# A change to a kernel

A Trainium2 kernel in raw Bass. Each change is traced through the code before it is run; then its result is given, and at the end why.

## The inputs

From the reference program:

~~~python
D_MODEL = 1024
BATCH = 1
SEQ = 256
DEPTH = 1
GRID_W = 64
CTX_LEN = 256
MIX_DIM = D_MODEL
ATT_DIM = MIX_DIM // 2
CONV_DIM = MIX_DIM - ATT_DIM
HEAD_DIM = 64
N_HEADS = ATT_DIM // HEAD_DIM
NA_ROWS = 8
NA_COLS = 16
CONV_WIDTH = 31
D_FF = 4 * D_MODEL
IN_PROJ_DIM = 3 * ATT_DIM + 2 * CONV_DIM
N_MOD = 6
ROPE_BASE = 10000.0
EPS = 1e-6
A_HEADS = 8
B_HEADS = 8
IDX_HEADS = 8
IDX_DIM = 64
DILATED_PATTERNS = ((128, 1), (512, 4), (2048, 16))
TOPK_MAX = 256
D_A = A_HEADS * HEAD_DIM
D_B = B_HEADS * HEAD_DIM
D_FF_2 = ((8 * D_MODEL + 767) // 768) * 256
ROPE_THETA = 10000.0
RMS_EPS = 1e-6
BLOCK = 128
ATTN_SCALE = HEAD_DIM ** -0.5
IDX_SCALE = (IDX_DIM ** -0.5) * (IDX_HEADS ** -0.5)
IN_SPLITS = (D_A, D_A, D_A, D_B, HEAD_DIM, HEAD_DIM, IDX_HEADS * IDX_DIM, IDX_DIM, IDX_HEADS, D_MODEL, D_MODEL)
IN_OFFSETS = tuple(int(o) for o in np.cumsum(IN_SPLITS)[:-1])
D_IN = int(sum(IN_SPLITS))
_drawn_inputs = setup_inputs
def setup_inputs(seed=0):
    out = dict(first_inputs(seed))
    for name, value in second_inputs(seed + 1).items():
        if name != "x":
            out[name + "_2"] = value
    return out
def setup_inputs(seed=0):
    import zlib
    import numpy as np
    out = dict(_drawn_inputs(seed))
    spreads = {}
    factors = {'norm1_g': 8.0,
     'norm2_g': 3.726,
     'dw_bias': 6.118,
     'conv_ln_g': 7.318,
     'conv_ln_b': 8.0,
     'rpb': 5.531,
     'norm_mix_2': 3.421,
     'norm_ffn_2': 4.065,
     'norm_final_2': 2.88}
    for name, (base, spread) in spreads.items():
        noise = np.random.default_rng([zlib.crc32(name.encode()), seed]).standard_normal(out[name].shape)
        drawn = base * np.exp(spread * noise) if base else spread * noise
        out[name] = __import__('jax').numpy.asarray(drawn.astype(out[name].dtype))
    for name, factor in factors.items():
        out[name] = (out[name] * factor).astype(out[name].dtype)
    return out
~~~

## The kernel

This version passes the check below. Parts that the changes do not touch are left out, as marked.

~~~python
import numpy as np
import concourse.bass as bass
from concourse import mybir
from contextlib import ExitStack
F32 = mybir.dt.float32
F32R = mybir.dt.float32r
ALU = mybir.AluOpType
ACT = mybir.ActivationFunctionType
AX = mybir.AxisListType
D = 1024
T = 256
NH = 8
# ... lines 13 to 18 left out
RH = 4
BASE = 16512
class Mem:
    def __init__(self, nc, ctx):
        def at(name, off_kb, shape, dt=F32):
            return nc.alloc_sbuf_tensor_at(name, shape, dt, offset=BASE + int(off_kb * KB))
        self.W32 = [at(f"W32_{i}", 8 * i, [128, 2048]) for i in range(RW)]
        self.WH = [at(f"WH_{i}", 32 + 8 * i, [128, 2048], F32R) for i in range(RH)]
        self.WL = [at(f"WL_{i}", 64 + 8 * i, [128, 2048], F32R) for i in range(RH)]
# ... lines 28 to 34 left out
        self.rope2 = at("rope2", o + 12, [128, 2, 2, 64])
        self.ident = at("ident", o + 13, [128, 128])
        self.ones = at("ones", o + 13.5, [128, 128])
# ... lines 38 to 53 left out
        self.AH = M("AH", 16, [128, 8, 256], F32R)
        self.AL = M("AL", 24, [128, 8, 256], F32R)
        self.CH = M("CH", 32, [128, 8, 256], F32R)
        self.CL = M("CL", 40, [128, 8, 256], F32R)
        self.csp = M("csp", 85, [128, 8, 32])
# ... lines 59 to 66 left out
        self.VC = M("VC", 64, [128, 2, 512])
# ... lines 68 to 71 left out
        self.hp = M("hp", 76, [128, 4, 288])
# ... lines 73 to 76 left out
        self.qrT = M("qrT", 32, [128, 4, 256])
        self.qT = M("qT", 36, [128, 4, 256])
        self.kT = M("kT", 40, [128, 4, 256])
        self.kcT = M("kcT", 44, [128, 4, 256])
# ... lines 81 to 91 left out
        self.raw = [M(f"raw{i}", 32 + 4 * i, [128, 2, 512]) for i in range(2)]
        self.rr = [M(f"rr{i}", 40 + 4 * i, [128, 2, 512]) for i in range(2)]
# ... lines 94 to 97 left out
        self.va = M("va", 64, [128, 2, 512])
# ... lines 99 to 102 left out
        self.Ob = M("Ob", 74, [128, 2, 512])
# ... lines 104 to 110 left out
        self.ga = M("ga", 32, [128, 2, D])
        self.gb = M("gb", 40, [128, 2, D])
        self.YH = [M(f"YH{i}", 56 - 8 * i, [128, 4, 256], F32R) for i in range(2)]
        self.YL = [M(f"YL{i}", 60 - 8 * i, [128, 4, 256], F32R) for i in range(2)]
        self.mrg = M("mrg", 0, [128, 2, D])
        self.mt = [M(f"mt{i}", 64 + 2 * i, [128, 512]) for i in range(2)]
        self.hT = self.S2[:, :].rearrange("p (k t) -> p k t", k=8)
        self.bank = [ctx.enter_context(nc.psum_tensor(f"bank{i}", [128, 512], F32)) for i in range(8)]
        self.turn_bank = {}
        v = self.vec
        self.n1, self.n2, self.b1, self.b2 = v[:, 0:8], v[:, 8:16], v[:, 16:32], v[:, 32:48]
        self.dw = v[:, 48:172].rearrange("p (c j) -> p c j", c=4)
# ... lines 123 to 132 stand in the diff
out_mm o1_turned o1_hi o1_lo res1 nscale_dve nscale_act n_turned n_dve n_act kn
m1_mm m2_mm mlp_act hid_turned hid_hi hid_lo btw
# ... lines 135 to 140 left out
class Waits:
    def __init__(self, engine):
        self.engine = engine
        self.done = {}
    def wait_ge(self, sem, value):
        if self.done.get(sem.name, 0) < value:
# ... lines 147 to 154 stand in the diff
M2_AT = {ct: 4 * i + 4 for i, ct in enumerate(M2_ORDER)}
GU_ORDER = [(0, 0), (1, 0), (0, 1), (1, 1)] + [(c, tb) for c in range(2, 11) for tb in range(2)]
GU_AT = {ct: 2 * i + 2 for i, ct in enumerate(GU_ORDER)}
DN_ORDER = [(c, tb) for c in range(9) for tb in range(2)] + [(9, 0), (10, 0), (9, 1), (10, 1)]
# ... lines 159 to 223 stand in the diff
        unit.landed = (S[f"l_w{u % RW}"], landed[u % RW])
        unit.read = unit.free
# ... lines 226 to 234 stand in the diff
    w = Waits(e)
    def load(n):
        unit = units[n]
        if n >= RW:
            old = units[n - RW]
            w.wait_ge(old.read[0], old.read[1])
        v = m.W32[n % RW][:, 0:unit.nk * unit.wid].rearrange("p (k n) -> p k n", k=unit.nk)
        for c0, cw, src in unit.pieces:
            e.dma_start(v[:, :, c0:c0 + cw], src).then_inc(S[f"l_w{n % RW}"], 16)
# ... lines 244 to 248 left out
    for tb in range(2):
        for n in range(2):
            e.wait_ge(S["y_out"], 2 * tb + n + 1)
# ... lines 252 to 267 stand in the diff
        e.tensor_tensor(m.stat[:, 40 + i:41 + i], m.stat[:, 24 + i:25 + i], m.stat[:, 94:95],
                        ALU.pow).then_inc(S["rstd"], 1)
# ... lines 270 to 286 left out
    e.memset(m.hp[:, :, 0:15], 0.0).then_inc(S["hp_zero"], 1)
    e.memset(m.hp[:, :, 271:288], 0.0).then_inc(S["hp_zero"], 1)
# ... lines 289 to 293 left out
    power(5)
    w.wait_ge(S["res1"], 8)
# ... lines 296 to 318 stand in the diff
    bank = m.bank
    free = [[] for _ in range(8)]
    turns = {"n": 0}
    def take(b):
        for sem, value in free[b]:
            w.wait_ge(sem, value)
        free[b] = []
    def frees(b, *pairs):
        free[b] = [(S[sem], value) for sem, value in pairs]
    def turn_bank(sem):
# ... lines 329 to 331 left out
        m.turn_bank[sem, turns[sem]] = b
# ... lines 333 to 341 left out
    def part(unit, H, L, k0, tb, bk, first, last, sem, ready, c0=0, cw=512):
        wh = m.WH[unit.n % RH][:, 0:unit.nk * unit.wid].rearrange("p (k n) -> p k n", k=unit.nk)
        wl = m.WL[unit.n % RH][:, 0:unit.nk * unit.wid].rearrange("p (k n) -> p k n", k=unit.nk)
        po = bank[bk][:, 0:cw]
        if first:
            take(bk)
        for k in range(unit.nk):
            sem_x, value = ready(k0 + k)
            w.wait_ge(S[sem_x], value)
            w.wait_ge(unit.lo[0], unit.lo[1] + k // (unit.nk // 2) + 1)
            hs = H[:, k0 + k, tb * 128:tb * 128 + 128]
            ls = L[:, k0 + k, tb * 128:tb * 128 + 128]
            e.matmul(po, hs, wh[:, k, c0:c0 + cw], start=first and k == 0, stop=False)
            e.matmul(po, hs, wl[:, k, c0:c0 + cw], start=False, stop=False)
            ins = e.matmul(po, ls, wh[:, k, c0:c0 + cw], start=False, stop=last and k == unit.nk - 1)
        ins.then_inc(S[sem], 1)
    def product(us, H, L, tb, bk, sem, ready, cw=512):
        for i, unit in enumerate(us):
# ... lines 360 to 374 left out
    def mod_first(h):
        for i in range(2):
            mod_unit(by[f"sh{h}"][i], 4 * i, 4, "ada1_mm")
        frees(4, ("rows1_dve", h + 1))
# ... lines 379 to 384 stand in the diff
            w.wait_ge(S[done], h + 1)
            for j in range(4):
                ins = e.matmul(bank[b][:, c0 + 2 * j:c0 + 2 * j + 2], rows[:, j * 128:j * 128 + 128], m.comb,
                               start=True, stop=True)
            ins.then_inc(S["rows1_turned"], 1)
        frees(b, ("mod1", 6 * h + 2))
    def x_ready(k):
        return "kx", k // 2 + 1
    def x_turn(i):
# ... lines 394 to 409 stand in the diff
        part(by["b"][1], m.AH, m.AL, 4, tb, 2 + tb, False, True, "b_mm", x_ready)
# ... lines 411 to 426 left out
    for tb in range(2):
        product(by["k"], m.CH, m.CL, tb, tb, "k_mm", c_ready)
        frees(tb, ("kc_out", tb + 1))
    for tb in range(2):
        product(by["q"], m.AH, m.AL, tb, 2 + tb, "q_mm", x_ready)
        frees(2 + tb, ("q_out", tb + 1))
    def qk_turn(src, i, done):
# ... lines 434 to 440 stand in the diff
    product(by["v"], m.AH, m.AL, 0, 0, "v_mm", x_ready)
    qk_turn(m.KC, 0, "kc_out")
    qk_turn(m.Q, 1, "q_out")
    product(by["v"], m.AH, m.AL, 1, 1, "v_mm", x_ready)
    for tb in range(2):
        frees(tb, ("v_out", tb + 1))
    qk_turn(m.KR, 2, "kr")
    qk_turn(m.QR, 3, "qr")
    def scores1(n):
# ... lines 450 to 457 stand in the diff
                 start=True, stop=True).then_inc(S["scores1"], 1)
# ... lines 459 to 464 left out
        h, tb = n // 2, n % 2
# ... lines 466 to 475 left out
    def mod_second(step):
        i, half = step // 2, step % 2
# ... lines 478 to 482 left out
    def mod_second_tail(i):
        rows = m.rows2[i % 2]
        b = turn_bank("rows2_turned")
        w.wait_ge(S["rows2"], i + 1)
        if i < 4:
            for j in range(4):
                ins = e.matmul(bank[b][:, 2 * j:2 * j + 2], rows[:, j * 128:j * 128 + 128], m.comb, start=True, stop=True)
        else:
            ins = e.matmul(bank[b][:, :], m.comb[:, 0:1].to_broadcast([128, 128]), rows[:, :], start=True, stop=True)
        ins.then_inc(S["rows2_turned"], 1)
        frees(b, ("mod2", i + 1))
# ... lines 494 to 518 left out
    def out1(i, tb):
        k0, n = ((4, 0), (4, 1), (0, 0), (0, 1))[i]
# ... lines 521 to 533 left out
    for tb in range(2):
# ... lines 535 to 544 left out
    def up1(c, tb, bk=None):
        bk = 4 + tb if bk is None else bk
# ... lines 547 to 554 left out
    def down1(c, tb, first, last, between=None):
# ... lines 556 to 572 left out
        for tb in range(2):
            down1(c - 1, tb, c == 1, False)
        for tb in range(2):
# ... lines 576 to 592 left out
    for tb in range(2):
        frees(4 + tb, ("p2_out", tb + 1))
        frees(2 + tb, ("p2_out", tb + 3))
    for tb in range(2):
# ... lines 597 to 618 left out
    for tb in range(2):
# ... lines 620 to 622 left out
    for tb in range(2):
        for i, unit in enumerate(by["ka"]):
# ... lines 625 to 629 left out
    for tb in range(2):
# ... lines 631 to 633 left out
    def gate(step):
        i, tb, half = step // 4, step // 2 % 2, step % 2
# ... lines 636 to 667 left out
    def y_turn(src, out, done):
        for tb in range(2):
            w.wait_ge(S[out], tb + 1)
            b = turn(four(src[:, tb, :]), done + "_turned")
            frees(b, (done + "_lo", tb + 1))
    step = 0
    gate(0)
    for a in range(2):
# ... lines 676 to 690 left out
# ... lines 691 to 717 stand in the diff
    out2(2, 1)
    out2(3, 1)
    def up2(c, tb, bk=None):
        bk = 4 + tb if bk is None else bk
# ... lines 722 to 741 left out
        for tb in range(2):
            down2(c - 1, tb, c == 1, False)
        for tb in range(2):
# ... lines 745 to 759 left out
# ... lines 760 to 766 stand in the diff
            unit = mine[split["n"]]
            split["n"] += 1
            w.wait_ge(unit.landed[0], unit.landed[1])
            if unit.before:
                w.wait_ge(unit.before.free[0], unit.before.free[1])
            half = unit.nk // 2 * unit.wid
            for p in range(2):
                c = slice(p * half, (p + 1) * half)
                e.activation(m.WH[unit.n % RH][:, c], m.W32[unit.w32][:, c], ACT.Copy).then_inc(S["w_hi"], 1)
    def copy(o, i, sem, scale=1.0):
        e.activation(o, i, ACT.Copy, scale=scale).then_inc(S[sem], 1)
    def square(i, src, junk, scale=1.0 / 32):
        e.activation(junk, src, ACT.Square, scale=scale, accum_out=m.stat[:, i:i + 1]).then_inc(S["sq_sum"], 1)
    def from_bank(sem, value, o, b, cols, done, scale=1.0):
        w.wait_ge(S[sem], value)
        copy(o, bank[b][:, cols], done, scale)
# ... lines 783 to 792 left out
    def two(hT, i):
        return hT[:, 2 * i:2 * i + 2, :].rearrange("p a b -> p (a b)")
# ... lines 795 to 799 left out
    for tb in range(2):
# ... lines 801 to 816 left out
    for tb in range(2):
        square(2 + tb, m.XC[:, tb, :], m.XC2[:, tb, :])
    hi()
    for tb in range(2):
# ... lines 821 to 829 left out
    for j in range(2):
        w.wait_ge(S["u_turned"], j + 1)
        copy(m.hp[:, 2 * j:2 * j + 2, 15:271], bank[m.turn_bank["u_turned", j + 1]][:, :].rearrange("p (j n) -> p j n", j=2), "hp")
    w.wait_ge(S["c_hat"], 2)
    for tb in range(2):
        from_bank("k_mm", 2 + 2 * tb, m.Kt[:, tb, :], 4 + tb, slice(0, 512), "k_out")
    for tb in range(2):
        from_bank("k_mm", 6 + 2 * tb, m.KC[:, tb, :], tb, slice(0, 512), "kc_out")
# ... lines 838 to 852 stand in the diff
# ... lines 853 to 880 left out
        if n == 13:
            w.wait_ge(S["conv_act"], 6)
            w.wait_ge(S["v_mm"], 8)
            copy(m.AH[:, 4:8, :].rearrange("p a b -> p (a b)"), m.cacc[:, :, :].rearrange("p a b -> p (a b)"), "conv_act")
        if PT1_AT[n][0] == "pt1_act":
            w.wait_ge(S["p1_turned"], n + 1)
# ... lines 887 to 893 stand in the diff
        b = m.turn_bank[turned, value]
        copy(H[:, k0:k0 + nj, tb * 128:tb * 128 + 128], bank[b][:, 0:nj * 128].rearrange("p (j n) -> p j n", j=nj), done)
    def norm_squares(i, res, values, tb):
        for n in range(2):
            w.wait_ge(S[res], values[n])
# ... lines 899 to 903 left out
    def norm_features(call, tb, A, B):
        ts = slice(tb * 128, tb * 128 + 128)
        b = m.turn_bank["n_turned", 2 * call + 2]
        w.wait_ge(S["n_turned"], 2 * call + 2)
        for j in range(4):
            e.activation(m.hT[:, 4 + j, ts], bank[b][:, j * 128:j * 128 + 128], ACT.Identity,
                         bias=B[:, 4 + j:5 + j] if B is not None else 0.0, scale=A[:, 4 + j:5 + j]).then_inc(S["n_act"], 1)
        w.wait_ge(S["n_act"], 5 * call + 4)
        copy(m.AH[:, 4:8, ts], m.hT[:, 4:8, ts], "n_act")
    for tb in range(2):
# ... lines 914 to 929 left out
    def relu_sq(c, tb, bk=None):
        bk = 4 + tb if bk is None else bk
# ... lines 932 to 957 left out
    for tb in range(2):
# ... lines 959 to 961 left out
        for tb in range(2):
# ... lines 963 to 965 left out
        for tb in range(2):
# ... lines 967 to 974 left out
    def between(tb):
        i = 8 + 4 * tb
        for n in range(2):
            for j in range(2):
                w.wait_ge(S["btw"], 10 * tb + 3 * n + 2 + j)
                square(i + 2 * n + j, m.X[:, tb, 512 * n:512 * n + 512], m.S1[:, tb, 512 * n:512 * n + 512])
        w.wait_ge(S["btw"], 10 * tb + 9)
        copy(m.S1[:, tb, 512:1024], m.X[:, tb, 512:1024], "nscale_act", m.stat[:, 56 + 3 * tb:57 + 3 * tb])
    between(0)
    hi(2)
    w.wait_ge(S["m1_mm"], 32)
    norm_features(2, 0, m.mix, None)
    hi()
    between(1)
    hi()
    norm_features(3, 1, m.mix, None)
    hi(3)
    w.wait_ge(S["m2_mm"], 64)
    for tb in range(2):
        from_bank("qi_mm", 2 + 2 * tb, m.raw[0][:, tb, :], 4 + tb, slice(0, 512), "p2_out")
    for tb in range(2):
        from_bank("s_mm", 2 + 2 * tb, m.small[:, tb, :], 2 + tb, slice(0, 200), "p2_out")
    hi(2)
    for tb in range(2):
# ... lines 999 to 1008 left out
    for tb in range(2):
# ... lines 1010 to 1025 left out
    for tb in range(2):
# ... lines 1027 to 1029 left out
    for tb in range(2):
# ... lines 1031 to 1034 left out
    def gate_out(i):
        dst = (m.ga if i < 4 else m.gb)[:, i % 2, 512 * (i // 2 % 2):512 * (i // 2 % 2) + 512]
        from_bank("g_mm", 2 * i + 2, dst, 4 + i % 2, slice(0, 512), "g_out")
    w.wait_ge(S["p2_turned"], 10)
    for g in range(16):
# ... lines 1040 to 1042 left out
        for tb in range(2):
# ... lines 1044 to 1047 left out
                w.wait_ge(S["pr2_turned"], g - 1)
# ... lines 1049 to 1059 stand in the diff
                w.wait_ge(S["pv2"], g - 2)
            copy(m.PT2[h % 3][:, :], bank[m.turn_bank["pr2_turned", g + 1]][:, 0:384], "pt2_act")
# ... lines 1062 to 1064 left out
    def sigmoid(t):
        v = t[:, :, :].rearrange("p a b -> p (a b)")
# ... lines 1067 to 1073 stand in the diff
    hi(2)
# ... lines 1075 to 1081 stand in the diff
    norm_scale(4, 0, 10)
    hi()
    w.wait_ge(S["out2_mm"], 4)
# ... lines 1085 to 1092 left out
    def silu_gate(c, tb, bk=None):
        bk = 4 + tb if bk is None else bk
# ... lines 1095 to 1114 left out
    for tb in range(2):
# ... lines 1116 to 1122 left out
        for tb in range(2):
# ... lines 1124 to 1127 left out
    for tb in range(2):
        hid_hi2(10, tb)
    for tb in range(2):
# ... lines 1131 to 1134 left out
def vector_program(e, m, S, units, by):
# ... lines 1136 to 1142 stand in the diff
        for _ in range(count):
            unit = mine[split["n"]]
            split["n"] += 1
            half = unit.nk // 2 * unit.wid
            for p in range(2):
# ... lines 1148 to 1154 stand in the diff
        e.tensor_scalar(o, a, scalar, None, ALU.mult).then_inc(S[sem], 1)
# ... lines 1156 to 1165 left out
    def two(t, i):
        return t[:, 2 * i:2 * i + 2, :].rearrange("p a b -> p (a b)")
# ... lines 1168 to 1177 left out
        for c0, k in ((8, kc), (0, ks)):
# ... lines 1179 to 1204 left out
    e.tensor_copy(m.csp[:, :, 0:2], m.cs[:, :].rearrange("p (k r) -> p k r", r=2)).then_inc(S["csp"], 1)
    for tb in range(2):
# ... lines 1207 to 1226 left out
    for tb in range(2):
# ... lines 1228 to 1230 left out
    for tb in range(2):
# ... lines 1232 to 1243 left out
    conv = {"n": 0}
    def taps(count):
        for _ in range(count):
            n = conv["n"]
            if n == 124:
                return
            conv["n"] += 1
            j, c = n // 4, n % 4
            src = m.hp[:, c, j:j + 256]
            if j == 0:
                w.wait_ge(S["hp"], 2)
                w.wait_ge(S["hp_zero"], 2)
                w.wait_ge(S["u"], 2)
                e.tensor_scalar(m.cacc[:, c, :], src, m.dw[:, c, 0:1], m.dwb[:, c:c + 1], ALU.mult,
                                ALU.add).then_inc(S["conv"], 1)
            else:
                w.wait_ge(S["conv"], n - 3)
                fused(m.cacc[:, c, :], src, m.dw[:, c, j:j + 1], m.cacc[:, c, :], ALU.mult, ALU.add, "conv")
    def rope(dst, src, nh, tab, s, tb, sem):
# ... lines 1263 to 1273 left out
        w.wait_ge(S["rope_mul"], mul["n"])
        tt(dv, dv, tv, ALU.add, sem)
    w.wait_ge(S["l_first"], 48)
    w.wait_ge(S["kc"], 4)
    for tb in range(2):
        w.wait_ge(S["k_out"], tb + 1)
# ... lines 1280 to 1308 stand in the diff
        m1, m2 = m.mneg[:, 2 * n:2 * n + 1], m.mneg[:, 2 * n + 1:2 * n + 2]
        w.wait_ge(S["scores1"], n + 1)
        e.reduce_max(m1, bank[b][:, 256:512], AX.X).then_inc(S["max1"], 1)
        w.wait_ge(S["max1"], 3 * n + 1)
        w.wait_ge(S[f"l_b{h % 4}"], 16 * (h // 4) + 16)
        w.wait_ge(S["qk_turned"], 8)
# ... lines 1315 to 1320 left out
    def mod_second_tail(i):
        b = m.turn_bank["rows2_turned", i + 1]
        w.wait_ge(S["rows2_turned"], i + 1)
        if i < 4:
            k0 = 4 * i
            tt(m.mod2[:, k0:k0 + 4, :], bank[b][:, 0:8].rearrange("p (k r) -> p k r", r=2),
               m.b2[:, k0:k0 + 4].unsqueeze(2).to_broadcast([128, 4, 2]), ALU.add, "mod2")
        else:
            g = (m.g1b, m.g2b)[i // 2 - 2]
            gv = g[:, 512 * (i % 2):512 * (i % 2) + 512]
            w.wait_ge(S["l_first"], 48)
            tt(gv, bank[b][:, :], gv, ALU.add, "mod2")
    def conv_norm(n):
# ... lines 1334 to 1345 left out
        if n == 13:
            w.wait_ge(S["conv_act"], 7)
# ... lines 1348 to 1366 stand in the diff
    tt(m.rl[:, 32:48], n16[:, :, 0], n16[:, :, 1], ALU.add, "rl1")
# ... lines 1368 to 1370 left out
    def o_out(o, tb, rv, sem):
        e.tensor_tensor(o[:, tb, :].rearrange("p (h e) -> p h e", e=64), bank[2 + tb][:, :].rearrange("p (h e) -> p h e", e=64),
                        rv.unsqueeze(2).to_broadcast([128, 8, 64]), ALU.mult).then_inc(S[sem], 1)
    w.wait_ge(S["rl1"], 2)
    for tb in range(2):
# ... lines 1376 to 1381 left out
    def split_lo(H, L, k0, nj, tb, turned, value, his, done):
        b = m.turn_bank[turned, value]
        ts = slice(tb * 128, tb * 128 + 128)
        w.wait_ge(S[his], value)
        e.tensor_tensor(L[:, k0:k0 + nj, ts], bank[b][:, 0:nj * 128].rearrange("p (j n) -> p j n", j=nj),
                        H[:, k0:k0 + nj, ts].bitcast(F32), ALU.subtract).then_inc(S[done], 1)
    for tb in range(2):
        split_lo(m.AH, m.AL, 0, 4, tb, "o1_turned", tb + 1, "o1_hi", "o1_lo")
    def residual1(n, tb):
        i = 4 * tb + 2 * n
        hn = slice(512 * n, 512 * n + 512)
# ... lines 1393 to 1402 left out
    def norm_features(call, tb, A, B):
# ... lines 1404 to 1442 left out
        for tb in range(2):
            hid_lo(c, 4, tb, 2 * c + tb + 1)
        lo(4 if c < 6 else 2)
# ... lines 1446 to 1452 stand in the diff
            xv, yv = m.X[:, tb, hn], m.S1[:, tb, hn]
# ... lines 1454 to 1457 left out
            w.wait_ge(S["btw"], i + 3 * n + 2)
# ... lines 1459 to 1464 stand in the diff
        mean_square(r, (j, j + 2))
        e.tensor_scalar(cz, col(j + 1), col(j + 3), None, ALU.add).then_inc(S["btw"], 1)
        w.wait_ge(S["btw"], i + 7)
        w.wait_ge(S["rstd"], r + 1)
        e.tensor_scalar(cr, cz, col(40 + r), col(40 + r), ALU.mult, ALU.mult).then_inc(S["btw"], 1)
        w.wait_ge(S["btw"], i + 8)
        e.tensor_scalar(col(25 + r), cr, EPS, None, ALU.add).then_inc(S["mean_sq"], 1)
# ... lines 1472 to 1475 left out
# ... lines 1476 to 1509 stand in the diff
        for tb in range(2):
# ... lines 1511 to 1514 left out
            else:
# ... lines 1516 to 1523 stand in the diff
    def best_steps():
# ... lines 1525 to 1539 left out
        e.tensor_scalar(m.mB[:, :], m.mB[:, :], -1.0, -NEG, ALU.add, ALU.mult).then_inc(S["idx"], 1)
# ... lines 1541 to 1544 left out
# ... lines 1545 to 1551 stand in the diff
        w.wait_ge(S["scores2"], g + 1)
        for tb in range(2):
# ... lines 1554 to 1557 left out
            e.tensor_tensor_reduce(out=m.s2[b][:, CC[tb]], in0=bank[b][:, pc], in1=bias[:, CC[tb]], scale=1.0, scalar=SENT,
                                   op0=ALU.add, op1=ALU.max, accum_out=m.mneg[:, i:i + 1]).then_inc(S["max2"], 1)
            w.wait_ge(S["max2"], 4 * g + 2 * tb + 1)
            times(m.rl[:, i:i + 1], m.mneg[:, i:i + 1], -1.0, "max2")
    def attend(a, bias, o, sem):
        for h in range(8):
# ... lines 1564 to 1570 stand in the diff
                    w.wait_ge(S["pv2"], g - 2)
                e.tensor_copy(m.PT2[h % 3][:, :], bank[m.turn_bank["pr2_turned", g + 1]][:, 0:384]).then_inc(S["pt2_dve"], 1)
# ... lines 1573 to 1580 left out
        for tb in range(2):
            o_out(o, tb, rv[:, :, tb], sem)
    w.wait_ge(S["p2_turned"], 10)
    w.wait_ge(S["l_second"], 48)
    attend(0, m.lnC, m.Oa, "oa_out")
# ... lines 1586 to 1614 stand in the diff
        tt(m.X[:, tb, hn], bank[2 * n + tb][:, :], m.X[:, tb, hn], ALU.add, sem)
    residual(0, 0, "out2_mm", 3, "res2")
# ... lines 1617 to 1622 stand in the diff
    norm_scale(1, 11, (18, 19))
    lo()
    def gated(c, tb, bk=None):
        bk = 4 + tb if bk is None else bk
        w.wait_ge(S["silu_g"], GU_AT[c, tb] // 2)
        if c > 1:
            w.wait_ge(S["hid_turned"], 16 + 2 * (c - 2) + tb + 1)
# ... lines 1630 to 1637 stand in the diff
# ... lines 1638 to 1642 left out
    for tb in range(2):
# ... lines 1644 to 1650 left out
        for tb in range(2):
# ... lines 1652 to 1655 left out
    for tb in range(2):
        hid_lo2(10, tb)
    for tb in range(2):
# ... lines 1659 to 1664 left out
        for n in range(2):
            hn = slice(512 * n, 512 * n + 512)
            fused(m.S1[:, tb, hn], m.X[:, tb, hn], col(40 + i), m.g2b[:, hn], ALU.mult, ALU.mult, "y_out")
    assert split["n"] == len(mine)
def build_program(nc, d, out):
    ctx = ExitStack()
    with ctx:
        m = Mem(nc, ctx)
        S = {name: ctx.enter_context(nc.semaphore(name)) for name in NAMES}
        units, by = weight_units(d, S)
# ... lines 1675 to 1681 stand in the diff
# ... lines 1682 to 1740 left out
~~~

## The check

Each version is built for the chip and then run in the instruction-level simulator with its race detector on. The run must end, and the outputs must be finite and agree with the reference within bounds. A version can fail by a data race, a semaphore race, a deadlock, NaN or inf, wrong values, a read of memory that it has not written, or a refusal by the build. The simulator fills memory that was never written with NaN and refuses most reads of bytes that still belong to an earlier tile.

## Change 1, to the kernel above

~~~diff
--- before.py
+++ after.py
@@ -123,10 +123,10 @@
         self.dwb, self.lng, self.lnb = v[:, 172:176], v[:, 176:180], v[:, 180:184]
         self.mix, self.ffn, self.comb = v[:, 184:192], v[:, 192:200], v[:, 200:202]
 NAMES = """l_cs l_x l_vec l_id l_xc l_first l_b0 l_b1 l_b2 l_b3 l_second l_fg l_nf l_w0 l_w1 l_w2 l_w3
-l_out w_hi w_lo_dve w_lo_pool eps ones silu_c csp hp_zero
+l_out w_hi w_lo eps ones silu_c csp hp_zero
 sq_sum mean_sq rstd ada1_mm rows1_dve rows1_act rows1_turned mod1
 x_hat x_turned hx_dve hx_act mx_dve mx_act kx c_hat c_turned hc_dve hc_act mc_dve mc_act kc
-a_mm b_mm gate_u u u_turned hp conv k_mm q_mm v_mm k_out kc_out q_out v_out vc_out rope_mul kr qr qk_turned qk_act qk_dve
+a_mm b_mm gate_u u u_turned hp conv k_mm q_mm v_mm k_out kc_out q_out v_out vc_out rope_mul kr qr qk_turned qk_act
 ada2_mm rows2 rows2_turned mod2
 scores1 max1 exp1 p1_turned pt1_act pt1_dve pv1 rl1 o1
 conv_sums conv_dve conv_act k_conv a2
@@ -147,8 +147,8 @@
             self.done[sem.name] = value
             self.engine.wait_ge(sem, value)
 class Unit:
-    def __init__(self, nk, wid, pieces, lo, free):
-        self.nk, self.wid, self.pieces, self.lo_engine, self.free = nk, wid, pieces, lo, free
+    def __init__(self, nk, wid, pieces, split, free):
+        self.nk, self.wid, self.pieces, self.split, self.free = nk, wid, pieces, split, free
 M1_ORDER = [(0, 0), (1, 0), (0, 1), (1, 1)] + [(c, tb) for c in range(2, 8) for tb in range(2)]
 M1_AT = {ct: 2 * i + 2 for i, ct in enumerate(M1_ORDER)}
 M2_ORDER = [(c, tb) for c in range(6) for tb in range(2)] + [(6, 0), (7, 0), (6, 1), (7, 1)]
@@ -159,65 +159,64 @@
 DN_AT = {ct: 2 * i + 2 for i, ct in enumerate(DN_ORDER)}
 def weight_units(d, S):
     units, by = [], {}
-    def add(name, w, k0, nk, cols, lo, free):
+    def add(name, w, k0, nk, cols, cut, free):
         pieces, c0 = [], 0
         for src, n0, cw in cols:
             pieces.append((c0, cw, d[src][k0 * 128:(k0 + nk) * 128, n0:n0 + cw].rearrange("(k p) n -> p k n", p=128)))
             c0 += cw
-        unit = Unit(nk, c0, pieces, lo, (S[free[0]], free[1]))
+        unit = Unit(nk, c0, pieces, cut, (S[free[0]], free[1]))
         units.append(unit)
         by.setdefault(name, []).append(unit)
-    def two(name, w, n0, lo, sem, values, wid=512):
+    def two(name, w, n0, cut, sem, values, wid=512):
         for i in range(2):
-            add(name, w, 4 * i, 4, [(w, n0, wid)], lo, (sem, values[i]))
-    two("sh0", "w_ada", 0, None, "ada1_mm", (1, 2))
-    two("sc0", "w_ada", 1024, None, "ada1_mm", (3, 4))
-    add("a", "w_in", 0, 4, [("w_in", 1536, 512)], "dve", ("a_mm", 2))
-    add("b", "w_in", 0, 4, [("w_in", 2048, 512)], "dve", ("b_mm", 2))
-    two("sh1", "w_ada", 512, None, "ada1_mm", (5, 6))
-    two("sc1", "w_ada", 1536, None, "ada1_mm", (7, 8))
-    add("a", "w_in", 4, 4, [("w_in", 1536, 512)], "dve", ("a_mm", 4))
-    add("b", "w_in", 4, 4, [("w_in", 2048, 512)], "dve", ("b_mm", 4))
-    two("k", "w_in", 512, "dve", "k_mm", (7, 8))
-    two("q", "w_in", 0, "dve", "q_mm", (3, 4))
-    two("v", "w_in", 1024, "dve", "v_mm", (7, 8))
+            add(name, w, 4 * i, 4, [(w, n0, wid)], cut, (sem, values[i]))
+    two("sh0", "w_ada", 0, False, "ada1_mm", (1, 2))
+    two("sc0", "w_ada", 1024, False, "ada1_mm", (3, 4))
+    add("a", "w_in", 0, 4, [("w_in", 1536, 512)], True, ("a_mm", 2))
+    add("b", "w_in", 0, 4, [("w_in", 2048, 512)], True, ("b_mm", 2))
+    two("sh1", "w_ada", 512, False, "ada1_mm", (5, 6))
+    two("sc1", "w_ada", 1536, False, "ada1_mm", (7, 8))
+    add("a", "w_in", 4, 4, [("w_in", 1536, 512)], True, ("a_mm", 4))
+    add("b", "w_in", 4, 4, [("w_in", 2048, 512)], True, ("b_mm", 4))
+    two("k", "w_in", 512, True, "k_mm", (7, 8))
+    two("q", "w_in", 0, True, "q_mm", (3, 4))
+    two("v", "w_in", 1024, True, "v_mm", (7, 8))
     for i, c0 in enumerate((3072, 3584, 4096, 4608, 2048, 2560, 5120, 5632)):
-        if i == 6:
-            for j, (k0, n) in enumerate(((4, 0), (4, 1), (0, 0), (0, 1))):
-                add("out", "w_out", k0, 4, [("w_out", 512 * n, 512)], "dve", ("out_mm", 5 + j))
-        two(("ada2", i), "w_ada", c0, None, "ada2_mm", (2 * i + 1, 2 * i + 2))
+        two(("ada2", i), "w_ada", c0, False, "ada2_mm", (2 * i + 1, 2 * i + 2))
+        if i % 2:
+            k0, n = ((4, 0), (4, 1), (0, 0), (0, 1))[i // 2]
+            add("out", "w_out", k0, 4, [("w_out", 512 * n, 512)], True, ("out_mm", 5 + i // 2))
     for c in range(9):
         if c < 8:
-            two(("m1", c), "w_mlp1", 512 * c, "dve", "m1_mm", (M1_AT[c, 1] - 1, M1_AT[c, 1]))
+            two(("m1", c), "w_mlp1", 512 * c, True, "m1_mm", (M1_AT[c, 1] - 1, M1_AT[c, 1]))
         if c:
             for j in range(2):
-                add(("m2", c - 1), "w_mlp2", 4 * (c - 1) + 2 * j, 2, [("w_mlp2", 0, 1024)], "dve",
+                add(("m2", c - 1), "w_mlp2", 4 * (c - 1) + 2 * j, 2, [("w_mlp2", 0, 1024)], True,
                     ("m2_mm", M2_AT[c - 1, 1] - 1 + j))
-    two("qi", "w_in_2", 2176, "pool", "qi_mm", (3, 4))
+    two("qi", "w_in_2", 2176, True, "qi_mm", (3, 4))
     for i in range(2):
-        add("s", "w_in_2", 4 * i, 4, [("w_in_2", 2048, 128), ("w_in_2", 2688, 72)], "pool", ("s_mm", 3 + i))
+        add("s", "w_in_2", 4 * i, 4, [("w_in_2", 2048, 128), ("w_in_2", 2688, 72)], True, ("s_mm", 3 + i))
     for i, (n, c0) in enumerate((("qb", 1536), ("qa", 0), ("ka", 512), ("va", 1024))):
-        two(n, "w_in_2", c0, "pool", "p2_mm", (4 * i + 3, 4 * i + 4))
+        two(n, "w_in_2", c0, True, "p2_mm", (4 * i + 3, 4 * i + 4))
     for i, c0 in enumerate((2760, 3272, 3784, 4296)):
-        two(("g", i), "w_in_2", c0, "pool", "g_mm", (4 * i + 3, 4 * i + 4))
+        two(("g", i), "w_in_2", c0, True, "g_mm", (4 * i + 3, 4 * i + 4))
     for n in range(2):
-        add("upa", "w_up_a_2", 0, 4, [("w_up_a_2", 512 * n, 512)], "pool", ("up_mm", 2 * n + 2))
+        add("upa", "w_up_a_2", 0, 4, [("w_up_a_2", 512 * n, 512)], True, ("up_mm", 2 * n + 2))
     for n in range(2):
-        add("upb", "w_up_b_2", 0, 4, [("w_up_b_2", 512 * n, 512)], "pool", ("up_mm", 2 * n + 6))
+        add("upb", "w_up_b_2", 0, 4, [("w_up_b_2", 512 * n, 512)], True, ("up_mm", n + 7))
     for i in range(2):
         for n in range(2):
-            add("out2", "w_out_2", 4 * i, 4, [("w_out_2", 512 * n, 512)], "pool", ("out2_mm", 5 + 2 * i + n))
+            add("out2", "w_out_2", 4 * i, 4, [("w_out_2", 512 * n, 512)], True, ("out2_mm", 5 + 2 * i + n))
     for c in range(12):
         if c < 11:
             for i in range(2):
                 add(("gu", c), "w_gate_2", 4 * i, 4, [("w_gate_2", 256 * c, 256), ("w_up_2", 256 * c, 256)],
-                    "dve" if c else "pool", ("gu_mm", GU_AT[c, 1] - 1 + i))
+                    True, ("gu_mm", GU_AT[c, 1] - 1 + i))
         if c:
-            add(("dn", c - 1), "w_down_2", 2 * (c - 1), 2, [("w_down_2", 0, 1024)], "dve",
+            add(("dn", c - 1), "w_down_2", 2 * (c - 1), 2, [("w_down_2", 0, 1024)], True,
                 ("dn_mm", DN_AT[c - 1, 1]))
     landed = [0] * RW
-    n_lo = {"dve": 0, "pool": 0}
-    split = [unit for unit in units if unit.lo_engine]
+    split = [unit for unit in units if unit.split]
     for u, unit in enumerate(units):
         unit.w32 = u % RW
         landed[u % RW] += 16 * len(unit.pieces)
@@ -226,9 +225,8 @@
     for u, unit in enumerate(split):
         unit.n = u
         unit.hi = 2 * u
-        n_lo[unit.lo_engine] += 2
-        unit.lo = (S["w_lo_" + unit.lo_engine], n_lo[unit.lo_engine] - 2)
-        unit.read = (unit.lo[0], n_lo[unit.lo_engine])
+        unit.lo = (S["w_lo"], 2 * u)
+        unit.read = (S["w_lo"], 2 * u + 2)
         unit.before = split[u - RH] if u >= RH else None
     return units, by
 def sync_program(e, m, S, units, out, d):
@@ -252,16 +250,8 @@
             e.dma_start(out[tb * 128:tb * 128 + 128, 512 * n:512 * n + 512],
                         m.S1[:, tb, 512 * n:512 * n + 512]).then_inc(S["l_out"], 16)
     e.wait_ge(S["l_out"], 64)
-def pool_program(e, m, S, by, d):
+def pool_program(e, m, S, d):
     w = Waits(e)
-    def lo(unit):
-        for p in range(2):
-            half = unit.nk // 2 * unit.wid
-            c = slice(p * half, (p + 1) * half)
-            w.wait_ge(S["w_hi"], unit.hi + p + 1)
-            hi = m.WH[unit.n % RH]
-            e.tensor_tensor(m.WL[unit.n % RH][:, c], m.W32[unit.w32][:, c], hi[:, c].bitcast(F32),
-                            ALU.subtract).then_inc(S["w_lo_pool"], 1)
     def power(i):
         w.wait_ge(S["eps"], 2)
         w.wait_ge(S["mean_sq"], i + 1)
@@ -296,23 +286,11 @@
     e.dma_start(m.g1b[:, :], d["final_g"].to_broadcast([128, D])).then_inc(S["l_fg"], 16)
     power(6)
     power(7)
-    for unit in by["qi"] + by["s"][0:1]:
-        lo(unit)
     power(8)
     power(9)
-    for unit in by["s"][1:] + by["qb"]:
-        lo(unit)
     w.wait_ge(S["btw"], 14)
     e.dma_start(m.g2b[:, :], d["norm_final"].to_broadcast([128, D])).then_inc(S["l_nf"], 16)
-    for name in ("qa", "ka", "va", ("g", 0), ("g", 1), ("g", 2), ("g", 3), "upa", "upb"):
-        for unit in by[name]:
-            lo(unit)
-    for unit in by["out2"]:
-        lo(unit)
-    power(10)
-    for unit in by["gu", 0]:
-        lo(unit)
-    for i in range(11, 14):
+    for i in range(10, 14):
         power(i)
 def tensor_program(e, m, S, by):
     w = Waits(e)
@@ -379,6 +357,7 @@
         for i in range(2):
             mod_unit(by[f"sc{h}"][i], 4 * i, 5, "ada1_mm")
         frees(5, ("rows1_act", h + 1))
+    def mod_turn(h):
         b = turn_bank("rows1_turned")
         w.wait_ge(S["l_vec"], 16)
         for rows, c0, done in ((m.rows1[h], 0, "rows1_dve"), (m.rows1[2 + h], 8, "rows1_act")):
@@ -394,16 +373,18 @@
         w.wait_ge(S["x_hat"], 2)
         b = turn(pair(m.S1, 2 * i), "x_turned")
         frees(b, ("hx_act" if i % 2 else "hx_dve", i // 2 + 1))
+    mod_first(0)
     x_turn(0)
     x_turn(1)
-    mod_first(0)
+    mod_turn(0)
     for tb in range(2):
         part(by["a"][0], m.AH, m.AL, 0, tb, tb, True, False, "a_mm", x_ready)
     x_turn(2)
     x_turn(3)
-    for tb in range(2):
-        part(by["b"][0], m.AH, m.AL, 0, tb, 2 + tb, True, False, "b_mm", x_ready)
     mod_first(1)
+    part(by["b"][0], m.AH, m.AL, 0, 0, 2, True, False, "b_mm", x_ready)
+    mod_turn(1)
+    part(by["b"][0], m.AH, m.AL, 0, 1, 3, True, False, "b_mm", x_ready)
     for tb in range(2):
         part(by["a"][1], m.AH, m.AL, 4, tb, tb, False, True, "a_mm", x_ready)
     for tb in range(2):
@@ -434,7 +415,7 @@
         for j in range(2):
             w.wait_ge(S[done], 2)
             b = turn(pair(src, 2 * j), "qk_turned")
-            frees(b, ("qk_dve" if j else "qk_act", i + 1))
+            frees(b, ("qk_act", 2 * i + j + 1))
     for tb in range(2):
         product(by["v"], m.CH, m.CL, tb, 4 + tb, "v_mm", c_ready)
         frees(4 + tb, ("vc_out", tb + 1))
@@ -450,8 +431,7 @@
         h, tb = n // 2, n % 2
         r = slice(64 * (h % 2), 64 * (h % 2) + 64)
         take(n % 2)
-        w.wait_ge(S["qk_act"], 4)
-        w.wait_ge(S["qk_dve"], 4)
+        w.wait_ge(S["qk_act"], 8)
         e.matmul(bank[n % 2][:, 0:256], m.qrT[r, h // 2, tb * 128:tb * 128 + 128], m.kT[r, h // 2, :],
                  start=True, stop=True)
         e.matmul(bank[n % 2][:, 256:512], m.qT[r, h // 2, tb * 128:tb * 128 + 128], m.kcT[r, h // 2, :],
@@ -691,27 +671,40 @@
         for tb in range(2):
             frees(2 + tb, ("ob_out" if a else "oa_out", tb + 1))
     UP_BANKS = (((4, 5), (0, 1)), ((2, 3), (4, 5)))
-    for i, us in enumerate((by["upa"], by["upb"])):
-        for n in range(2):
-            for tb in range(2):
-                part(us[n], m.YH[i], m.YL[i], 0, tb, UP_BANKS[i][n][tb], True, True, "up_mm",
-                     lambda k: ("yb_lo" if i else "ya_lo", tb + 1))
-                frees(UP_BANKS[i][n][tb], ("merge", 4 + 2 * (2 * tb + n) + 1 if i else 2 * n + tb + 1))
-        if i == 0:
-            y_turn(m.Ob, "ob_out", "yb")
-    for tb in range(2):
+    def up_a(n, tb):
+        bk = UP_BANKS[0][n][tb]
+        part(by["upa"][n], m.YH[0], m.YL[0], 0, tb, bk, True, True, "up_mm", lambda k: ("ya_lo", tb + 1))
+        frees(bk, ("merge", 2 * n + tb + 1))
+    def up_b(n, tb):
+        bk = UP_BANKS[1][n][tb]
+        part(by["upb"][n], m.YH[1], m.YL[1], 0, tb, bk, True, True, "up_mm", lambda k: ("yb_lo", tb + 1))
+        frees(bk, ("merge", 4 + 2 * (2 * tb + n) + 1))
+    def merged_turn(tb):
         for i in range(2):
             w.wait_ge(S["merge"], 4 + 4 * tb + 2 * i + 2)
             b = turn(four(m.mrg[:, tb, 512 * i:512 * i + 512]), "mrg_turned")
             frees(b, ("mrg_lo", 2 * tb + i + 1))
+    up_a(0, 0)
+    up_a(0, 1)
+    y_turn(m.Ob, "ob_out", "yb")
+    up_a(1, 0)
+    up_a(1, 1)
+    up_b(0, 0)
+    up_b(1, 0)
+    up_b(0, 1)
+    merged_turn(0)
+    up_b(1, 1)
     def out2(j, tb):
         i, n = j // 2, j % 2
         part(by["out2"][j], m.AH, m.AL, 4 * i, tb, 2 * n + tb, i == 0, i == 1, "out2_mm",
              lambda k: ("mrg_lo", 2 * tb + i + 1))
         if i:
             frees(2 * n + tb, ("res2", 2 * tb + n + 1))
-    for j in range(4):
-        out2(j, 0)
+    out2(0, 0)
+    out2(1, 0)
+    merged_turn(1)
+    out2(2, 0)
+    out2(3, 0)
     out2(0, 1)
     out2(1, 1)
     norm_turn(4, 0)
@@ -760,7 +753,7 @@
 def scalar_program(e, m, S, units, by, d):
     w = Waits(e)
     bank = m.bank
-    mine = [unit for unit in units if unit.lo_engine]
+    mine = [unit for unit in units if unit.split]
     split = {"n": 0}
     def hi(count=1):
         for _ in range(count):
@@ -838,15 +831,18 @@
     hi(2)
     for tb in range(2):
         from_bank("q_mm", 2 + 2 * tb, m.Q[:, tb, :], 2 + tb, slice(0, 512), "q_out", 0.125)
-    w.wait_ge(S["v_mm"], 4)
-    for i, dst in ((0, m.kcT), (1, m.qT)):
-        w.wait_ge(S["qk_turned"], 2 * i + 1)
-        copy(two(dst, 0), bank[m.turn_bank["qk_turned", 2 * i + 1]][:, :], "qk_act")
+    def qk_features(i, dst):
+        for j in range(2):
+            w.wait_ge(S["qk_turned"], 2 * i + j + 1)
+            copy(two(dst, j), bank[m.turn_bank["qk_turned", 2 * i + j + 1]][:, :], "qk_act")
+    for tb in range(2):
+        from_bank("v_mm", 2 * tb + 2, m.VC[:, tb, :], 4 + tb, slice(0, 512), "vc_out")
+    qk_features(0, m.kcT)
+    qk_features(1, m.qT)
     for tb in range(2):
         from_bank("v_mm", 6 + 2 * tb, m.V[:, tb, :], tb, slice(0, 512), "v_out")
-    for i, dst in ((2, m.kT), (3, m.qrT)):
-        w.wait_ge(S["qk_turned"], 2 * i + 1)
-        copy(two(dst, 0), bank[m.turn_bank["qk_turned", 2 * i + 1]][:, :], "qk_act")
+    qk_features(2, m.kT)
+    qk_features(3, m.qrT)
     w.wait_ge(S["qk_turned"], 8)
     for n in range(16):
         b = n % 2
@@ -887,7 +883,7 @@
             if n > 2:
                 w.wait_ge(S["pv1"], n - 2)
             copy(m.PT1[n % 3][:, :], bank[m.turn_bank["p1_turned", n + 1]][:, :], "pt1_act")
-        if 10 <= n < 14:
+        if n % 4 == 2:
             hi()
     def split_hi(H, k0, nj, tb, turned, value, done):
         w.wait_ge(S[turned], value)
@@ -1049,11 +1045,10 @@
             e.activation(m.P2[h % 2][:, cc], m.s2[h % 2][:, cc], ACT.Exp, bias=m.rl[:, i:i + 1],
                          accum_out=m.lsum[:, i:i + 1]).then_inc(S["exp2"], 1)
         step = 1 + 9 * a + h
-        if step < 16:
-            if step % 4 in (0, 3):
-                hi()
-            if step % 2:
-                gate_out(step // 2)
+        if h in ((2, 3, 6, 7), (1, 2, 5, 6))[a]:
+            hi()
+        if step < 16 and step % 2:
+            gate_out(step // 2)
         if PT2_AT[g][0] == "pt2_act":
             w.wait_ge(S["pr2_turned"], g + 1)
             if h > 2:
@@ -1067,7 +1062,6 @@
         e.activation(v, v, ACT.Sigmoid).then_inc(S["g_sig"], 1)
     w.wait_ge(S["g_out"], 8)
     sigmoid(m.ga)
-    hi(2)
     for tb in range(2):
         split_hi(m.YH[1], 0, 4, tb, "yb_turned", tb + 1, "yb_hi")
     sigmoid(m.gb)
@@ -1075,7 +1069,8 @@
     for tb in range(2):
         for i in range(2):
             split_hi(m.AH, 4 * i, 4, tb, "mrg_turned", 2 * tb + i + 1, "mrg_hi")
-    hi()
+        if tb == 0:
+            hi(2)
     s = norm_squares(16, "res2", (1, 2), 0)
     next(s)
     next(s)
@@ -1136,7 +1131,7 @@
     w = Waits(e)
     bank = m.bank
     stat = m.stat
-    mine = [unit for unit in units if unit.lo_engine == "dve"]
+    mine = [unit for unit in units if unit.split]
     split = {"n": 0}
     mul = {"n": 0}
     def lo(count=1):
@@ -1148,7 +1143,7 @@
                 c = slice(p * half, (p + 1) * half)
                 w.wait_ge(S["w_hi"], unit.hi + p + 1)
                 e.tensor_tensor(m.WL[unit.n % RH][:, c], m.W32[unit.w32][:, c], m.WH[unit.n % RH][:, c].bitcast(F32),
-                                ALU.subtract).then_inc(S["w_lo_dve"], 1)
+                                ALU.subtract).then_inc(S["w_lo"], 1)
     def tt(o, a, b, op, sem):
         e.tensor_tensor(o, a, b, op).then_inc(S[sem], 1)
     def times(o, a, scalar, sem):
@@ -1280,29 +1275,16 @@
         if tb:
             w.wait_ge(S["kr"], 1)
         rope(m.KR[:, tb, :], m.Kt[:, tb, :], 8, m.rope1, 16, tb, "kr")
-    taps(12)
+    taps(24)
     lo(2)
     taps(8)
-    w.wait_ge(S["q_mm"], 4)
     for tb in range(2):
         w.wait_ge(S["q_out"], tb + 1)
         w.wait_ge(S["kr"], 2)
         if tb:
             w.wait_ge(S["qr"], 1)
         rope(m.QR[:, tb, :], m.Q[:, tb, :], 8, m.rope1, 16, tb, "qr")
-    taps(24)
-    def qk_features(i, dst):
-        w.wait_ge(S["qk_turned"], 2 * i + 2)
-        e.tensor_copy(two(dst, 1), bank[m.turn_bank["qk_turned", 2 * i + 2]][:, :]).then_inc(S["qk_dve"], 1)
-    w.wait_ge(S["v_mm"], 4)
-    qk_features(0, m.kcT)
-    qk_features(1, m.qT)
-    taps(26)
-    for tb in range(2):
-        w.wait_ge(S["v_mm"], 2 * tb + 2)
-        e.tensor_copy(m.VC[:, tb, :], bank[4 + tb][:, :]).then_inc(S["vc_out"], 1)
-    qk_features(2, m.kT)
-    qk_features(3, m.qrT)
+    taps(44)
     def soft1(n):
         h, tb = n // 2, n % 2
         b = n % 2
@@ -1348,19 +1330,16 @@
             tt(flat(m.AL[:, 4:8, :]), flat(m.cacc[:, :, :]), flat(m.AH[:, 4:8, :]).bitcast(F32), ALU.subtract, "k_conv")
     for n in range(16):
         soft1(n)
-        if n > 1 and n % 2 == 0:
-            mod_second_tail(n // 2 - 1)
-        if n < 8:
-            taps(6)
-        elif n == 8:
-            taps(124)
-        else:
+        taps(3 if n % 4 == 3 else 6)
+        if n > 8:
             conv_norm(n)
         if PT1_AT[n][0] == "pt1_dve":
             w.wait_ge(S["p1_turned"], n + 1)
             w.wait_ge(S["pv1"], n - 2)
             e.tensor_copy(m.PT1[n % 3][:, :], bank[m.turn_bank["p1_turned", n + 1]][:, :]).then_inc(S["pt1_dve"], 1)
-        if n > 10 and n < 15:
+        if n > 1 and n % 2 == 0:
+            mod_second_tail(n // 2 - 1)
+        if n % 4 == 3:
             lo()
     n16 = m.lsum[:, 0:32].rearrange("p (n r) -> p n r", r=2)
     w.wait_ge(S["exp1"], 32)
@@ -1446,7 +1425,7 @@
     hid_lo(7, 4, 0, 15)
     lo()
     hid_lo(7, 4, 1, 16)
-    def between(tb):
+    def between(tb, blocks):
         i = 10 * tb
         for n in range(2):
             hn = slice(512 * n, 512 * n + 512)
@@ -1459,6 +1438,7 @@
             w.wait_ge(S["sq_sum"], 8 + 4 * tb + 2 * n + 1)
             w.wait_ge(S["l_fg"], 16)
             tt(xv, xv, m.g1b[:, hn], ALU.mult, "btw")
+        lo(blocks)
         j, r = 8 + 4 * tb, 6 + 2 * tb
         cz, cr, c2 = col(54 + 3 * tb), col(55 + 3 * tb), col(56 + 3 * tb)
         w.wait_ge(S["sq_sum"], j + 4)
@@ -1476,34 +1456,41 @@
         w.wait_ge(S["nscale_act"], 3 + tb)
         w.wait_ge(S["nscale_dve"], 3 + tb)
         times(m.X[:, tb, :], m.X[:, tb, :], col(40 + r), "btw")
-    between(0)
+    between(0, 0)
+    lo()
     w.wait_ge(S["m1_mm"], 32)
     norm_features(2, 0, m.mix, None)
-    between(1)
+    lo()
+    between(1, 2)
     norm_features(3, 1, m.mix, None)
     def rope2(dst, src, nh, tb):
         w.wait_ge(S["p2_r"], turned2["n"])
         turned2["n"] += 1
         rope(dst, src, nh, m.rope2, 32, tb, "p2_r")
-    def projected(out, i):
-        for tb in range(2):
-            w.wait_ge(S["p2_out"], out + tb)
-            rope2(m.rr[i][:, tb, :], m.raw[i][:, tb, :], 8, tb)
+    def projected(out, i, tb):
+        w.wait_ge(S["p2_out"], out + tb)
+        rope2(m.rr[i][:, tb, :], m.raw[i][:, tb, :], 8, tb)
+    def features2(value, o):
+        w.wait_ge(S["p2_turned"], value)
+        e.tensor_copy(o, bank[m.turn_bank["p2_turned", value]][:, :]).then_inc(S["p2_dve"], 1)
     turned2 = {"n": 0}
     w.wait_ge(S["l_second"], 48)
-    projected(1, 0)
+    projected(1, 0, 0)
+    lo(2)
+    projected(1, 0, 1)
     w.wait_ge(S["p2_out"], 4)
     for i, c0 in ((0, 0), (1, 128)):
         for tb in range(2):
             rope2(m.skk[i][:, tb, :], m.small[:, tb, c0:c0 + 64].unsqueeze(1).to_broadcast([128, 2, 64]), 2, tb)
-    projected(5, 1)
-    def features2(value, o):
-        w.wait_ge(S["p2_turned"], value)
-        e.tensor_copy(o, bank[m.turn_bank["p2_turned", value]][:, :]).then_inc(S["p2_dve"], 1)
+    lo(2)
+    projected(5, 1, 0)
+    projected(5, 1, 1)
     features2(4, two(m.qiT, 1))
-    w.wait_ge(S["p2_turned"], 4)
-    projected(7, 0)
+    lo(2)
+    projected(7, 0, 0)
+    projected(7, 0, 1)
     features2(6, two(m.qbT, 1))
+    lo(2)
     CC = (slice(0, 128), slice(128, 384))
     for h in range(8):
         w.wait_ge(S["dot_relu"], h + 1)
@@ -1516,8 +1503,10 @@
                 w.wait_ge(S["idx"], 2 * h - 1 + tb)
                 fused(m.sco[:, CC[tb]], rv, wv, m.sco[:, CC[tb]], ALU.mult, ALU.add, "idx")
     w.wait_ge(S["p2_turned"], 6)
-    projected(9, 1)
+    for tb in range(2):
+        projected(9, 1, tb)
     features2(8, two(m.qaT, 1))
+    lo(2)
     w.wait_ge(S["idx"], 16)
     w.wait_ge(S["l_second"], 48)
     fused(m.sco[:, :], m.sco[:, :], IDX_SCALE, m.caus[:, :], ALU.mult, ALU.add, "idx")
@@ -1545,7 +1534,6 @@
     def best_few(count):
         for _ in range(count):
             next(best, None)
-    best_few(20)
     def soft2(g, bias):
         a, h = g // 8, g % 8
         b = h % 2
@@ -1564,7 +1552,9 @@
             g = 8 * a + h
             soft2(g, bias)
             if a == 0:
-                best_few(6)
+                best_few(5)
+            if h in ((0, 2, 4, 5, 7), (0, 2, 3, 6, 7))[a]:
+                lo()
             if PT2_AT[g][0] == "pt2_dve":
                 w.wait_ge(S["pr2_turned"], g + 1)
                 if h > 2:
@@ -1586,29 +1576,39 @@
     best_few(40)
     w.wait_ge(S["idx"], 52)
     attend(1, m.mB, m.Ob, "ob_out")
-    for tb in range(2):
-        split_lo(m.YH[1], m.YL[1], 0, 4, tb, "yb_turned", tb + 1, "yb_hi", "yb_lo")
     UP_BANKS = (((4, 5), (0, 1)), ((2, 3), (4, 5)))
-    w.wait_ge(S["g_sig"], 1)
-    for n in range(2):
-        for tb in range(2):
-            hn = slice(512 * n, 512 * n + 512)
-            w.wait_ge(S["up_mm"], 2 * n + tb + 1)
-            tt(m.mrg[:, tb, hn], bank[UP_BANKS[0][n][tb]][:, :], m.ga[:, tb, hn], ALU.mult, "merge")
-    w.wait_ge(S["g_sig"], 2)
-    for tb in range(2):
-        for n in range(2):
-            i = 4 + 2 * (2 * tb + n)
-            hn = slice(512 * n, 512 * n + 512)
-            w.wait_ge(S["up_mm"], 2 * n + tb + 5)
-            if n:
-                w.wait_ge(S["merge"], i)
-            tt(m.mt[tb][:, :], bank[UP_BANKS[1][n][tb]][:, :], m.gb[:, tb, hn], ALU.mult, "merge")
-            w.wait_ge(S["merge"], i + 1)
-            tt(m.mrg[:, tb, hn], m.mrg[:, tb, hn], m.mt[tb][:, :], ALU.add, "merge")
-    for tb in range(2):
+    def merge_a(n, tb):
+        hn = slice(512 * n, 512 * n + 512)
+        w.wait_ge(S["g_sig"], 1)
+        w.wait_ge(S["up_mm"], 2 * n + tb + 1)
+        tt(m.mrg[:, tb, hn], bank[UP_BANKS[0][n][tb]][:, :], m.ga[:, tb, hn], ALU.mult, "merge")
+    def merge_b(n, tb):
+        i = 4 + 2 * (2 * tb + n)
+        hn = slice(512 * n, 512 * n + 512)
+        w.wait_ge(S["g_sig"], 2)
+        w.wait_ge(S["up_mm"], 4 + 2 * tb + n + 1)
+        w.wait_ge(S["merge"], i)
+        tt(m.mt[tb][:, :], bank[UP_BANKS[1][n][tb]][:, :], m.gb[:, tb, hn], ALU.mult, "merge")
+        w.wait_ge(S["merge"], i + 1)
+        tt(m.mrg[:, tb, hn], m.mrg[:, tb, hn], m.mt[tb][:, :], ALU.add, "merge")
+    def merged_lo(tb):
         for i in range(2):
             split_lo(m.AH, m.AL, 4 * i, 4, tb, "mrg_turned", 2 * tb + i + 1, "mrg_hi", "mrg_lo")
+    merge_a(0, 0)
+    merge_a(0, 1)
+    for tb in range(2):
+        split_lo(m.YH[1], m.YL[1], 0, 4, tb, "yb_turned", tb + 1, "yb_hi", "yb_lo")
+    merge_a(1, 0)
+    merge_a(1, 1)
+    lo(2)
+    merge_b(0, 0)
+    merge_b(1, 0)
+    merge_b(0, 1)
+    merged_lo(0)
+    lo()
+    merge_b(1, 1)
+    lo()
+    merged_lo(1)
     def residual(n, tb, mm, value, sem):
         hn = slice(512 * n, 512 * n + 512)
         w.wait_ge(S[mm], value)
@@ -1617,6 +1617,7 @@
     residual(1, 0, "out2_mm", 4, "res2")
     norm_scale(0, 10, (16, 17))
     norm_features(4, 0, m.ffn, None)
+    lo()
     residual(0, 1, "out2_mm", 7, "res2")
     lo()
     residual(1, 1, "out2_mm", 8, "res2")
@@ -1630,8 +1631,9 @@
         tt(m.hid[c % 2][:, tb, 0:256], bank[bk][:, 256:512], m.rel[tb][:, 0:256], ALU.mult, "hid2")
     def hid_lo2(c, tb):
         hid_lo(c, 2, tb, 16 + 2 * c + tb + 1)
+    norm_features(5, 1, m.ffn, None)
+    lo()
     gated(0, 0)
-    norm_features(5, 1, m.ffn, None)
     gated(1, 0, 0)
     lo()
     gated(0, 1)
@@ -1675,7 +1677,7 @@
         block = ctx.enter_context(nc.Block())
         block.tensor(lambda e: tensor_program(e, m, S, by))
         block.sync(lambda e: sync_program(e, m, S, units, out, d))
-        block.gpsimd(lambda e: pool_program(e, m, S, by, d))
+        block.gpsimd(lambda e: pool_program(e, m, S, d))
         block.scalar(lambda e: scalar_program(e, m, S, units, by, d))
         block.vector(lambda e: vector_program(e, m, S, units, by))
 def rope_tables(pos_of, width):
~~~

### Trace

1. Hunks in order.
 - Names and units: `w_lo_dve` and `w_lo_pool` become `w_lo`, `qk_dve` goes, every split unit uses `w_lo` at 2u, `out` units are interleaved with `ada2`, and upb's free value becomes n+7.
 - Pool: all `lo` work is removed; powers 10..13 become one loop.
 - Tensor: `mod_first`/`mod_turn` are parted, `qk_turn` frees by `qk_act`, and `up_a`, `up_b`, `merged_turn`, `out2` are reordered.
 - Scalar: takes the VC copies and all qk copies; `hi` moves in both attentions and around the merge.
 - Vector: `mine` is all split units; taps, `soft1` order, `between(tb, blocks)`, projections, `attend`, merge and residual gain `lo` calls.

2. qk copies. Each `qk_turn(src, i, ...)` makes two turns freed at `qk_act` 2i+1 and 2i+2. Scalar copies j=0,1 for i=0..3, so the counter ends at 8, and `scores1` waits 8. kcT (44) and qT (36) lie over CL and CH; the copy loop for VC waits `v_mm` 2 and then 4, after the last CH/CL product. That closes the overwrite. VC's printed alias partners are `va` and `mt`; whether others stand in left-out lines is not shown.

3. Modulation order. `mod_turn(0)` stays after x_turn 0 and 1, and `mod_turn(1)` after x_turn 2 and 3, so the turn-bank rotation is unchanged. `mod_first(1)` needs units 6..9; unit 9 loads after unit 5 is split, which needs no b product. No cycle.

4. `out` interleave. Units before ada2 number 18, so out0..3 are units 22, 27, 32, 37. Unit 27 reuses the slot of 23, freed at `ada2_mm` 5; scalar takes it at n=6. Unit 26 (step 7) needs out0's `lo`, done at n=3. Units 32 and 37 behave alike at n=10 and n=14. The tensor step lines are left out, but the margins are several steps.

5. Merge. `up_mm` now counts a(0,0)1, a(0,1)2, a(1,0)3, a(1,1)4, b(0,0)5, b(1,0)6, b(0,1)7, b(1,1)8. upb0's last use is 7 and upb1's is 8, which equals n+7. `merge_b` waits 4+2tb+n+1: 5, 6, 7, 8 in its issue order. `merged_turn(0)` waits merge 6 and 8, produced by (0,0) and (1,0), whose matmuls precede it. `out2(0,0)` on bank 0 waits merge 3; `out2(1,0)` on bank 2 waits merge 5. This closes.

6. Count of `lo`. The former pool units are qi 2, s 2, qb 2, qa 2, ka 2, va 2, g 8, upa 2, upb 2, out2 4, gu0 2, in all 30. Vector gains 1+1+2 near `between`, then five `lo(2)`, making 14; attend adds 5+5, making 24; merge adds 4, residual 1, after `norm_features(5)` 1. Total 30, so the final assertion holds.

7. Attend and after. Index those units 0..29. `hi` of index 24 waits its slot's `before.free`, `up_mm` 2, which comes only after attention, so at most 24 `hi` may precede the end of attention. The unchanged `hi(2)` after `sigmoid(gb)` gives 24 and 25, before vector's `lo(2)` for them. Then `hi(2)` after merged tb 0 gives 26 and 27, which need `up_mm` 7 and 8; both are reachable. Scalar attend indices 16..23 need `lo` 12..19: `lo` 14 is at a=0 h=0 and `lo` 19 at a=1 h=0, ahead of their users. This closes.

8. Around `between`, does each vector `lo` find its `hi`? Vector's last m2 unit is split before `between(0, 0)`, since the m2 products that feed `between` need it. So the new calls take index 0 (after `between(0,0)`), index 1 (after `norm_features(2)`), and indices 2 and 3 inside `between(1, 2)`.

9. Scalar's printed, unchanged order is `between(0)`; `hi(2)`; `norm_features(2)`; `hi()`; `between(1)`; `hi()`; `norm_features(3)`; `hi(3)`. If nothing of this group is split earlier, `hi` gives 0, 1, then 2, and index 3 comes only after `between(1)`.

10. Can scalar be one unit ahead? The `hi` calls of the left-out MLP lines are not printed. One ahead would make the `hi()` after `between(1)` index 4, qb0, whose `before` is qi0 with free `qi_mm` 3. That is a second-token-block product, and scalar would stall on it before its own `norm_features(3, 1)` half. The old pool also split exactly `by["qi"] + by["s"][0:1]`, three units, before `power(8)`, and s1 only after `power(9)`. Both match a scalar with three `hi` before `between(1)`. The lead is therefore most likely zero, though not printed.

11. Follow it. In `between(1, 2)` vector issues `btw` up to 16, then `lo(2)`. Index 2 passes. Index 3 waits `w_hi` at `unit.hi + 1`. Scalar finishes its squares (they need `btw` up to 16), then waits `w.wait_ge(S["btw"], 10 * tb + 9)` = 19. `btw` 17, 18 and 19 are issued by vector after `lo(2)`. Scalar's `hi()` for index 3 stands behind that wait. Vector waits for scalar and scalar for vector.

12. `between(0, 0)` has no such block, and the later `lo(2)` after `projected(1, 0, 0)` takes 4 and 5, given by `hi(3)`. Only the tb 1 call is exposed.

13. Weighing: counts, banks and the merge order close. The moved tail in `soft1` and VC's aliases rest on left-out lines. The strongest finding is the circular wait in `between(1, 2)`, certain on every schedule if scalar has no lead. The forecast is a hang there; the doubt is the unprinted `hi` count.

Verdict before the run: it deadlocks (chance of passing: 42 in 100).

### Result

The version deadlocked.

~~~text
DeadlockException: Deadlock detected!
simulate(): machine quiescent with 12 timeline(s) still parked — deadlock:
  Core 0: DVE waits for ACT, ACT waits for DVE.
  Core 0: DVE is stuck at I-6486 (TensorTensor, kernel.py:1145): w_hi (Sem118) is 98 and must be >= 99. ACT I-5074 (Activation, kernel.py:768) would add 1, but comes 2 instructions after I-5071, where ACT is stuck; 115 more instructions would add to it.
  Core 0: ACT is stuck at I-5071 (Activation, kernel.py:770): btw (Sem202) is 16 and must be >= 19. DVE I-6491 (TensorScalarPtr, kernel.py:1446) would add 1, but comes 3 instructions after I-6486, where DVE is stuck; 3 more instructions would add to it.
  Core 0: PL is stuck at I-4511 (TensorTensor, kernel.py:258): mean_sq (Sem126) is 8 and must be >= 9. DVE I-6490 (TensorScalarPtr, kernel.py:1158) would add 1, but comes 2 instructions after I-6486, where DVE is stuck; 5 more in
~~~

## Trying a fix

Step 11 found it: DVE at kernel.py:1145 needs `w_hi` 99 (it is 98), index 3's first half; ACT at 770 needs `btw` 19 (it is 16). One `lo` must follow `btw` 19 and precede `norm_features(3, 1, m.mix, None)`, matching scalar's unchanged order. The Pool line is cut.

~~~diff
--- before.py
+++ after.py
@@ -1462,5 +1462,6 @@
     norm_features(2, 0, m.mix, None)
     lo()
-    between(1, 2)
+    between(1, 1)
+    lo()
     norm_features(3, 1, m.mix, None)
     def rope2(dst, src, nh, tb):
~~~

Index 2 needs `w_hi` 98, already reached, so vector goes on to `btw` 19; scalar then leaves `between(1)` and its `hi()` supplies 99 and 100 before either engine enters its last norm features. The total of `lo` calls is unchanged, and index 3 still precedes `projected(1, 0, 0)`. Attention and merge recount cleanly on printed lines. The risk is a later hang or race in left-out scalar `hi` and tensor lines, which no run has reached. Chance of passing: 77 in 100.

The patched version passed the check.

The run confirms that the patch cures the cycle and that no second fault follows in the check; the patched version was not run on a chip. It gives up one of the two splits before the statistics. "One `lo` must follow `btw` 19" holds only while scalar's order stays as it is: its `hi()` could instead move before `between(1)` (not run). That the `lo` must precede call 3 was a guess at left-out tensor lines. Nor is call 3 "its last norm features": calls 4 and 5 follow.

## Why change 1 failed

An engine stopped at a semaphore wait cannot issue the increment behind it. This comes from the code and the message. The Trainium skill's page on debugging hangs names unsatisfiable semaphore waits as a cause, so a chip would hang too (not run). Before the change, Pool made the low half of `by["s"][1:]` after `power(9)`, so Vector's statistics never stood behind scalar's `hi()` for that unit.

The trace in hindsight. The forecast was right, and step 11 decided it. Step 10 rested on left-out `hi` calls in the MLP part and called a lead of zero likely. The count settles it: 46 split units come before `qi`, and `w_hi` at 98 is 49 units of two increments, so scalar had split three of this group. Step 4 left tensor lines open, and step 13 named VC's aliases and the moved tail as open; the patched version keeps all of these unchanged, so the check found no fault there. The count of 30 in step 6 holds, and the patched version passes the final assertion with it.

To carry over. When splitting work moves from one engine into the middle of another engine's chain, write down for each moved wait which unit it needs, and check that the producing engine issues that unit before it waits for results that come later in the same chain.
